# A change to a kernel

A Trainium2 kernel in Tile. Each change is traced through the code before it is run; then its result is given, and at the end why.

## The inputs

From the reference program:

~~~python
D_MODEL = 1024
BATCH = 1
SEQ = 512
DEPTH = 2
GROUP_WIDTH = D_MODEL // 4
MIX_WIDTH = 4 * GROUP_WIDTH
FOX_HEADS = 4
FOX_HEAD_DIM = GROUP_WIDTH // FOX_HEADS
Q_BLOCK = 128
GLA_HEADS = 4
GLA_DV = GROUP_WIDTH // GLA_HEADS
GLA_DK = GLA_DV // 2
GLA_GATE_RANK = 16
GLA_GATE_TAU = 16.0
GLA_CHUNK = 64
MLA_HEADS = 4
MLA_NOPE_DIM = 64
MLA_ROPE_DIM = 32
MLA_V_DIM = GROUP_WIDTH // MLA_HEADS
MLA_Q_LORA = 256
MLA_KV_LORA = 128
ROPE_THETA = 10000.0
SSM_D_INNER = GROUP_WIDTH
SSM_HEAD_DIM = 64
SSM_HEADS = SSM_D_INNER // SSM_HEAD_DIM
SSM_GROUPS = 2
SSM_STATE = 128
SSM_CONV = 4
SSM_CHUNK = 128
SSM_CONV_DIM = SSM_D_INNER + 2 * SSM_GROUPS * SSM_STATE
FFN_HIDDEN = -(-8 * D_MODEL // (3 * 256)) * 256
EPS = 1e-6
IN_COLS = sum(IN_SPLITS)
kernel_name = "hybrid_fox_gla_mla_ssd_block"
~~~

The reference program's inputs, by name, type and shape:

~~~text
x: float32 [1, 512, 1024]
positions: int32 [1, 512]
norm1: float32 [2, 1024]
w_in: float32 [2, 1024, 3000]
fox_f_bias: float32 [2, 4]
gla_gate_w2: float32 [2, 16, 128]
gla_gate_b: float32 [2, 128]
gla_out_norm: float32 [2, 64]
mla_q_norm: float32 [2, 256]
mla_w_uq: float32 [2, 256, 384]
mla_kv_norm: float32 [2, 128]
mla_w_ukv: float32 [2, 128, 512]
ssm_conv_w: float32 [2, 4, 768]
ssm_conv_b: float32 [2, 768]
ssm_dt_bias: float32 [2, 4]
ssm_A_log: float32 [2, 4]
ssm_D: float32 [2, 4]
ssm_norm: float32 [2, 256]
w_out: float32 [2, 1024, 1024]
norm2: float32 [2, 1024]
w_gate: float32 [2, 1024, 2816]
w_up: float32 [2, 1024, 2816]
w_down: float32 [2, 2816, 1024]
final_norm: float32 [1024]
~~~

## The kernel

This version passes the check below. Parts that the changes do not touch are left out, as marked.

~~~python
import numpy as np
import concourse.bass as bass
import concourse.tile as tile
from concourse import mybir
AF = mybir.ActivationFunctionType
ALU = mybir.AluOpType
F32 = mybir.dt.float32
F32R = mybir.dt.float32r
I32 = mybir.dt.int32
PSUM = bass.MemoryType.PSUM
P = 128
T = 512
NB = T // P
D = 1024
KC = D // P
HID = 2816
HC = HID // P
EPS = 1e-6
FQ, FK, FV, FF = 0, 256, 512, 768
GQ, GK, GV, GR, GG = 772, 900, 1028, 1284, 1540
MCQ, MCKV, MKR = 1556, 1812, 1940
SZ, SXBC, SDT = 1972, 2228, 2996
NEG = -1.0e30
TAU = 16.0
AHEAD = 2
RAWS, PARTS = 2, 3
LOOKAHEAD = 2
RATE_F, RATE_M, RATE_S, RATE_G = 2, 2, 1, 2
WARM = 7
ROPE_AT = 3
SECOND_HALF = 4
FIRST = """T0 T1 N0 A0 T2 N1 P00 B0 T3 N2 P01 Y0 P02 N3 T4 P03 A1 Y1 T5 P10 B1 N4 P11 P12 X2 P13 N5 Q0 T6 P04 P14 Q1 Q2
X3 N6 P05 P15 T7 Q3 Q4 W2 X4 N7 P06 P16 Q5 X5 Q6 P07 P17 Q7 X6 X7 W3 R0"""
ORDERED = {mybir.EngineType.PE, mybir.EngineType.DVE, mybir.EngineType.Activation}
FRONT_COLS = (GR, GR + 128, SZ, SZ + 128) + tuple(SXBC + 128 * j for j in range(6))
RINGS = dict(a=8, b=8, c=8, l=8, rg=2, m=2, gv=2, fv=2, as_=2, at=2, g=4, f=6)
ACT_SET = "natural_log_exp_and_others"
HID_PARTS = ((0, 8), (8, 15), (15, 22))
def _rope_inv():
    return np.float32(10000.0) ** (-(np.arange(16, dtype=np.float32) / np.float32(16.0)))
def _consts():
    c = np.zeros((P, 2), np.float32)
    d = np.arange(P) % 32
    c[:, 0] = _rope_inv()[d % 16]
    c[:, 1] = np.where(d < 16, -1.0, 1.0)
    return c
def _pieces():
    full = 6.283185307179586476925286766559
    rest, out = full, []
    for bits in (8, 8, 8, 24):
        m, e = np.frexp(rest)
        q = np.floor(m * 2.0 ** bits) / 2.0 ** bits * 2.0 ** e
        out.append(float(np.float32(q)))
        rest = rest - out[-1]
    return out
def trunk(tc, I, out, depth=2):
    nc = tc.nc
    PE, V, S, G = nc.tensor, nc.vector, nc.scalar, nc.gpsimd
    def blk(i, n=P):
        return slice(i * n, (i + 1) * n)
    from contextlib import ExitStack
    with ExitStack() as es:
        pool = lambda name, bufs=1, **k: es.enter_context(tc.tile_pool(name=name, bufs=bufs, **k))
        cp = pool("const")
        xp = pool("resid")
        ap = pool("act", bufs=8)
        wp = pool("weights", bufs=3)
        sp = pool("small", bufs=1)
        mp = pool("mix", bufs=1)
        pj = pool("psum_proj", bufs=2, space=PSUM)
        pm = pool("psum_mix", bufs=4, space=PSUM)
        pa = pool("psum_acc", bufs=2, space=PSUM)
        def ps_proj(name):
            return pj.tile([P, T], F32, tag="pj", name=name)
        def ps_mix(name):
            return pm.tile([P, T], F32, tag="pm", name=name)
        def ps_acc(name):
            return pa.tile([P, T], F32, tag="pa", name=name)
        def tmp(tag, name, cols=T, dt=F32, parts=P):
            return mp.tile([parts, cols], dt, tag=tag, bufs=RINGS[tag], name=name)
        xb = []
        def load_x(n):
            for k in range(len(xb), n):
                t = tmp("a", f"x_{k}")
                nc.sync.dma_start(t.rearrange("p (b c) -> p b c", b=NB),
                                  I["x"][0].rearrange("(b p) c -> p b c", p=P)[:, :, blk(k)])
                xb.append(t)
        load_x(2)
        prn = tmp("f", "prn", P, parts=16)
        nc.scalar.dma_start(prn, I["norm1"].rearrange("l (k p) -> (l k) p", p=P))
        pcn = cp.tile([P, 16], F32, name="pcn")
        pcv = cp.tile([P, 98], F32, name="pcv")
        col = lambda i: pcn[:, i:i + 1] if i < 16 else pcv[:, i - 16:i - 15]
        ones = cp.tile([P, P], F32, name="ones")
        V.memset(ones, 1.0)
        onec = ones[:, 0:1]
        ident = cp.tile([P, P], F32, name="ident")
        G.affine_select(ident, ones, pattern=[[-1, P]], compare_op=ALU.is_equal, fill=0.0, base=0,
                        channel_multiplier=1)
        pps = ps_mix("pps")
        for _ in range(WARM):
            PE.matmul(pps[:, P:2 * P], lhsT=ones, rhs=ones, start=True, stop=True)
        PE.transpose(pps[:, 0:16], prn, ident[0:16, 0:16])
        V.tensor_copy(pcn, pps[:, 0:16])
        S.preload_act_table_set(ACT_SET)
        tri = cp.tile([P, P], F32, name="tri")
        G.affine_select(tri, ones, pattern=[[1, P]], compare_op=ALU.is_ge, fill=0.0, base=0,
                        channel_multiplier=-1)
        zeros = tmp("f", "zeros", P)
        V.memset(zeros, 0.0)
        maskT = cp.tile([P, P], F32, name="maskT")
        G.affine_select(maskT, zeros, pattern=[[1, P]], compare_op=ALU.is_ge, fill=NEG, base=0,
                        channel_multiplier=-1)
        maskA = cp.tile([P, T], F32, name="maskA")
        V.memset(maskA, 0.0)
        G.affine_select(maskA[:, 384:512], zeros, pattern=[[-1, P]], compare_op=ALU.is_ge, fill=-NEG, base=0,
                        channel_multiplier=1)
        ones_h = cp.tile([P, P], F32, name="ones_h")
        V.memset(ones_h, 0.0)
        V.memset(ones_h[0:64, 0:64], 1.0)
        V.memset(ones_h[64:128, 64:128], 1.0)
        gmask = cp.tile([P, 64], I32, name="gmask")
        sel = cp.tile([40, 4, P], F32R, name="sel")
        def selectors():
            for half in range(2):
                V.tensor_copy(gmask[blk(half, 64)], tri[blk(half, 64), blk(half, 64)])
            for h in range(4):
                V.tensor_tensor(sel[:, h, :], ident[0:40, 4 + h:5 + h].broadcast_to((40, P)),
                                ident[0:40, 36 + h:37 + h].broadcast_to((40, P)), op=ALU.add)
        def load_vectors():
            prow = tmp("f", "prow", P)
            for r0, src in ((0, I["norm2"].rearrange("l (k p) -> (l k) p", p=P)),
                            (16, I["ssm_conv_w"].rearrange("l t (k p) -> (l t k) p", p=P)),
                            (64, I["ssm_conv_b"].rearrange("l (k p) -> (l k) p", p=P)),
                            (76, I["gla_gate_b"]),
                            (78, I["mla_q_norm"].rearrange("l (k p) -> (l k) p", p=P)),
# ... lines 137 to 146 left out
        bc = cp.tile([P, 2, 16], F32, name="bc")
        for i, nm in enumerate(("fox_f_bias", "ssm_dt_bias", "ssm_A_log", "ssm_D")):
            nc.gpsimd.dma_start(bc[:, :, 4 * i:4 * i + 4], I[nm].unsqueeze(0).broadcast_to((P, 2, 4)))
        rc = cp.tile([P, 2], F32, name="rc")
        dcol = cp.tile([P, 2, 2], F32, name="dcol")
        gsgn = cp.tile([P, 8], F32, name="gsgn")
        gbias = cp.tile([P, 2, 8], F32, name="gbias")
        gfac = cp.tile([P, 2, 8], F32, name="gfac")
        def gate_constants():
            V.memset(gsgn[:, 0:4], -1.0)
            V.memset(gsgn[:, 4:8], 1.0)
            V.tensor_tensor(gbias, bc[:, :, 0:8], gsgn.unsqueeze(1).broadcast_to((P, 2, 8)), op=ALU.mult)
            V.memset(gfac, -1.0)
            S.activation(gfac[:, :, 4:8], bc[:, :, 8:12], AF.Exp)
            V.tensor_scalar(gfac[:, :, 4:8], gfac[:, :, 4:8], -1.0, None, op0=ALU.mult)
            for c in range(2):
                for hh in range(2):
                    V.tensor_copy(dcol[blk(hh, 64), :, c:c + 1],
                                  bc[blk(hh, 64), :, 12 + 2 * c + hh:13 + 2 * c + hh])
        cs = cp.tile([P, T], F32, name="cs")
        def rope_angles():
            ang, kk, ab = tmp("g", "ang"), tmp("g", "kk"), tmp("g", "ab")
            posi = tmp("g", "posi", T, I32)
            nc.gpsimd.dma_start(posi, I["positions"].broadcast_to((P, T)))
            nc.gpsimd.dma_start(rc, I["rope_const"])
            V.tensor_copy(ang, posi)
            V.tensor_scalar(ang, ang, rc[:, 0:1], None, op0=ALU.mult)
            V.tensor_scalar(kk, ang, float(1.0 / (2.0 * np.pi)), 12582912.0, op0=ALU.mult, op1=ALU.add)
            V.tensor_scalar(kk, kk, -12582912.0, None, op0=ALU.add)
            for c in _pieces():
                V.scalar_tensor_tensor(ang, kk, -c, ang, op0=ALU.mult, op1=ALU.add)
            pi = float(np.nextafter(np.float32(np.pi), np.float32(0)))
            V.tensor_scalar(ang, ang, pi, -pi, op0=ALU.min, op1=ALU.max)
            V.scalar_tensor_tensor(ab, ang, -1.0, ang, op0=ALU.mult, op1=ALU.max)
            V.tensor_scalar(ab, ab, -1.0, float(np.pi / 2), op0=ALU.mult, op1=ALU.add)
            V.memset(cs[0:64], 1.0)
            return ang, ab
        def rope_tables(ang, ab):
            S.activation(cs[64:96], ab[64:96], AF.Sin)
            last = S.activation(cs[96:128], ang[96:128], AF.Sin)
            V.tensor_scalar(cs[96:128], cs[96:128], rc[96:128, 1:2], None, op0=ALU.mult)
            return last
        class Weights:
            def __init__(self):
                self.queue, self.loaded, self.ready, self.n = [], [], [], 0
            def add(self, load, nk, ncol, pack=None):
                self.queue.append((load, nk, ncol, pack))
            def load(self):
                load, nk, ncol, pack = self.queue.pop(0)
                i, n = self.n, nk * ncol
                self.n += 1
                raw = wp.tile([P, 1024], F32, tag="wr", bufs=RAWS, name=f"wr{i}")
                load(raw[:, :n].rearrange("p (k c) -> p k c", k=nk), raw)
                self.loaded.append((raw, i, nk, ncol, pack))
            def split(self, pieces=1):
                if not self.loaded:
                    self.load()
                raw, i, nk, ncol, pack = self.loaded.pop(0)
                n = nk * ncol
                h, lo = (wp.tile([P, 1024], F32R, tag=f"w{c}", bufs=PARTS, name=f"w{c}{i}") for c in "hl")
                if pack is None:
                    for c in (blk(j, n // pieces) for j in range(pieces)):
                        S.copy(h[:, c], raw[:, c])
                        V.tensor_tensor(lo[:, c], raw[:, c], h.bitcast(F32)[:, c], op=ALU.subtract)
                        yield h, lo
                else:
                    for dst, src in pack:
                        S.copy(dst(h), src(raw))
                        V.tensor_tensor(dst(lo), src(raw), dst(h.bitcast(F32)), op=ALU.subtract)
                    nk, ncol = pack_shape[nk, ncol]
                    n = nk * ncol
                self.ready.append(tuple(t[:, :n].rearrange("p (k c) -> p k c", k=nk) for t in (h, lo)))
            def prefetch(self, n):
                while (self.queue or self.loaded) and len(self.ready) < n:
                    for _ in self.split():
                        pass
            def get(self):
                self.prefetch(AHEAD + 1)
                return self.ready.pop(0)
        W = Weights()
        pack_shape = {(2, 384): (2, 512), (1, 512): (1, 512)}
        def add_block(*srcs):
            nk = sum(s.shape[0] for s in srcs) // P
            def load(v, raw):
                k = 0
                for s in srcs:
                    n = s.shape[0] // P
                    nc.sync.dma_start(v[:, k:k + n, :], s.rearrange("(k p) c -> p k c", p=P))
                    k += n
            W.add(load, nk, srcs[0].shape[1])
        def add_small(l):
            def load(v, raw):
                G.memset(raw, 0.0)
                w = I["w_in"][l].rearrange("(k p) c -> p k c", p=P)
                for dst, src, n in ((0, FF, 4), (4, SDT, 4), (32, GG, 16), (64, MKR, 32), (96, MKR + 16, 16),
                                    (112, MKR, 16)):
                    nc.sync.dma_start(v[:, :, dst:dst + n], w[:, :, src:src + n])
            W.add(load, KC, P)
        def add_mla(l):
            v8 = lambda t, n: t[:, :8 * n].rearrange("p (k c) -> p k c", k=8)
            cut = lambda a, n, w: (lambda t: v8(t, w)[:, :, a:a + n])
            W.add(lambda v, raw: nc.sync.dma_start(v, I["mla_w_uq"][l].rearrange("(k p) c -> p k c", p=P)), 2, 384,
                  [(cut(d0, n, 128), cut(s0, n, 96)) for d0, s0, n in ((0, 0, 96), (96, 80, 16), (112, 64, 16))])
            dst = lambda i: (lambda t: t[:, blk(i, 256)].rearrange("p (h c) -> p h c", h=4))
            src = lambda i: (lambda t: t[:, :512].rearrange("p (h c) -> p h c", h=4)[:, :, blk(i, 64)])
            W.add(lambda v, raw: nc.sync.dma_start(raw[:, :512], I["mla_w_ukv"][l]), 1, 512,
                  [(dst(i), src(i)) for i in range(2)])
        def layer_weights(l):
            win, wout = I["w_in"][l], I["w_out"][l]
            cols = lambda c0: add_block(win[:, c0:c0 + P])
            for c0 in FRONT_COLS[:2]:
                cols(c0)
            add_small(l)
            for c0 in FRONT_COLS[2:] + (FK, FQ):
                cols(c0)
            tok = lambda c0: (add_block(win[0:512, c0:c0 + 256]), add_block(win[512:1024, c0:c0 + 256]))
            tok(FV)
            for c0 in (FK + P, FQ + P, MCKV, MCQ, MCQ + P, GQ, GK):
                cols(c0)
            tok(GV)
            add_mla(l)
            for i in range(4):
                add_block(wout[768:1024, blk(i, 256)], wout[0:256, blk(i, 256)])
            for r0 in (256, 512):
                for i in range(2):
                    add_block(wout[r0:r0 + 256, blk(i, 512)])
            for j0, j1 in HID_PARTS:
                for j in range(j0, j1):
                    add_block(I["w_gate"][l][:, blk(j)])
                    add_block(I["w_up"][l][:, blk(j)])
                for m in range(KC):
                    add_block(I["w_down"][l, j0 * P:j1 * P, blk(m)])
        for l in range(depth):
            layer_weights(l)
        def prod(ps, w, act, c0=0, ks=None, t=slice(0, T), nk=None):
            wh, wl = w
            n = len(act) if ks is None else nk or KC
            for k in range(n) if ks is None else ks:
                ah, al = (a[:, t] for a in act[k])
                PE.matmul(ps, lhsT=wh[:, k, c0:c0 + P], rhs=ah, start=k == 0, stop=False)
                PE.matmul(ps, lhsT=wl[:, k, c0:c0 + P], rhs=ah, start=False, stop=False)
                last = PE.matmul(ps, lhsT=wh[:, k, c0:c0 + P], rhs=al, start=False, stop=k == n - 1)
            return last
        def prod_tok(ps, parts, b):
            n = len(parts)
            for k, ((ah, al), wh, wl) in enumerate(parts):
                PE.matmul(ps, lhsT=ah[:, blk(b)], rhs=wh, start=k == 0, stop=False)
                PE.matmul(ps, lhsT=ah[:, blk(b)], rhs=wl, start=False, stop=False)
                PE.matmul(ps, lhsT=al[:, blk(b)], rhs=wh, start=False, stop=k == n - 1)
        def rsqrt(ps, n, tag, name, r=None):
            v, t = tmp(tag, f"{name}v"), tmp(tag, f"{name}t")
            r = tmp(tag, f"{name}r") if r is None else r
            V.tensor_scalar(v, ps, 1.0 / n, EPS, op0=ALU.mult, op1=ALU.add)
            S.activation(t, v, AF.Ln)
            S.activation(r, t, AF.Exp, scale=-0.5)
            S.activation(t, r, AF.Square)
            V.scalar_tensor_tensor(v, t, -0.5, v, op0=ALU.mult, op1=ALU.mult)
            V.scalar_tensor_tensor(r, v, 1.5, r, op0=ALU.add, op1=ALU.mult)
            return r
        def rsqrt_col(src, name, n=NB):
            v, t = (sp.tile([P, n], F32, tag=f"rc{i}", name=f"{name}{i}") for i in "vt")
            r = sp.tile([P, n], F32, tag="rcr", bufs=2, name=f"{name}c")
            V.tensor_scalar(v, src, 1.0 / D, EPS, op0=ALU.mult, op1=ALU.add)
            S.activation(t, v, AF.Ln)
            S.activation(r, t, AF.Exp, scale=-0.5)
            V.tensor_tensor(t, r, r, op=ALU.mult)
            V.scalar_tensor_tensor(v, t, -0.5, v, op0=ALU.mult, op1=ALU.mult)
            V.scalar_tensor_tensor(r, v, 1.5, r, op0=ALU.add, op1=ALU.mult)
            return r
        class Norm:
            def __init__(self, g0, name):
                self.g0, self.name, self.act = g0, name, []
            def chunk(self, k, src=None):
                name, g = self.name, col(self.g0 + k)
                src = xT[k] if src is None else src
                ah = ap.tile([P, T], F32R, tag="ah", name=f"{name}h{k}")
                al = ap.tile([P, T], F32R, tag="al", name=f"{name}l{k}")
                high = S.activation(ah, src, AF.Copy, scale=g)
                V.scalar_tensor_tensor(al, src, g, ah.bitcast(F32), op0=ALU.mult, op1=ALU.subtract)
                self.act.append((ah, al))
                return high
            def square(self, k):
                if k == 0:
                    self.acc = tmp("g", f"{self.name}acc")
                    S.activation(self.acc, xT[k], AF.Square)
                else:
                    sq = tmp("f", f"{self.name}q{k}")
                    S.activation(sq, xT[k], AF.Square)
                    (V if k == KC - 1 else G).tensor_tensor(self.acc, self.acc, sq, op=ALU.add)
            def columns(self):
                self.ps = ps_mix(f"{self.name}ms")
                for b in range(NB):
                    PE.matmul(self.ps[:, b:b + 1], lhsT=self.acc[:, blk(b)], rhs=onec, start=True, stop=True)
                self.col = rsqrt_col(self.ps[:, 0:4], self.name)
            def spread(self):
                dg = tmp("f", f"{self.name}dg")
                V.tensor_tensor(dg.rearrange("p (b t) -> p b t", b=NB), ident.unsqueeze(1).broadcast_to((P, NB, P)),
                                self.col.unsqueeze(2).broadcast_to((P, NB, P)), op=ALU.mult)
                ps = ps_mix(f"{self.name}sp")
                PE.matmul(ps, lhsT=ones, rhs=dg, start=True, stop=True)
                r = sp.tile([P, T], F32, tag="rn", name=f"{self.name}r")
                S.copy(r, ps)
                return r
            def first_two(self, pa_, pb_, split=KC - 1, with_col=True):
                wa, wb = W.get(), W.get()
                for ks in (range(split), range(split, KC)):
                    for ps, w in ((pa_, wa), (pb_, wb)):
                        last = prod(ps, w, self.act, ks=ks)
                with tc.issue_after(last.ins):
                    if with_col:
                        self.columns()
                        return self.spread()
                    ps = ps_mix(f"{self.name}ms")
                    PE.matmul(ps, lhsT=ones, rhs=self.acc, start=True, stop=True)
                    return rsqrt(ps, D, "f", self.name, sp.tile([P, T], F32, tag="rn", name=f"{self.name}r"))
        def mix_tile(name):
            return tmp("m", f"{name}mix")
        def mix_operand(src, name):
            h = ap.tile([P, T], F32R, tag="ah", name=f"{name}mh")
            lo = ap.tile([P, T], F32R, tag="al", name=f"{name}ml")
            S.copy(h, src)
            V.tensor_tensor(lo, src, h.bitcast(F32), op=ALU.subtract)
            return h, lo
        def joint_gates(l, sm, res):
            ps = ps_mix(f"jg{l}")
            for b in range(NB):
                PE.transpose(ps[:, 8 * b:8 * b + 8], sm[0:8, blk(b)], ident[0:8, 0:8])
            j = lambda nm: sp.tile([P, 4, 8], F32, tag=f"j{nm}", name=f"j{nm}{l}")
            f2 = lambda t: t.rearrange("p b c -> p (b c)")
            bcast = lambda t: t.unsqueeze(1).broadcast_to((P, 4, 8))
            y, e, s, s2, p, spl, a, csum, tot = (j(n) for n in ("y", "e", "s", "q", "p", "sp", "a", "cs", "tot"))
            V.tensor_tensor(y, ps[:, 0:32].rearrange("p (b c) -> p b c", b=4), bcast(gsgn), op=ALU.mult)
            V.tensor_tensor(y, y, bcast(gbias[:, l, :]), op=ALU.add)
            V.scalar_tensor_tensor(e, y, -1.0, y, op0=ALU.mult, op1=ALU.max)
            S.activation(e, e, AF.Exp, scale=-1.0)
            V.tensor_scalar(s, e, 2.0, None, op0=ALU.add)
            V.reciprocal(s, s)
            V.tensor_tensor(s, e, s, op=ALU.mult)
            V.tensor_tensor(s2, s, s, op=ALU.mult)
            V.tensor_scalar(p, s2, 2.0 / 17, None, op0=ALU.mult)
            for k in range(7, 0, -1):
                V.scalar_tensor_tensor(p, p, 2.0 / (2 * k + 1), s2, op0=ALU.add, op1=ALU.mult)
            V.scalar_tensor_tensor(p, p, 2.0, s, op0=ALU.add, op1=ALU.mult)
            V.scalar_tensor_tensor(spl, y, 0.0, p, op0=ALU.max, op1=ALU.add)
            V.tensor_tensor(a, spl, bcast(gfac[:, l, :]), op=ALU.mult)
            yield
            pc_ = ps_mix(f"jc{l}")
            PE.matmul(pc_[:, 0:32], lhsT=tri, rhs=f2(a), start=True, stop=True)
            PE.matmul(pc_[:, 32:64], lhsT=ones, rhs=f2(a), start=True, stop=True)
            V.tensor_copy(f2(csum), pc_[:, 0:32])
            V.tensor_copy(f2(tot), pc_[:, 32:64])
            pre = sp.tile([P, 3, 4], F32, tag="jpre", name=f"jpre{l}")
            V.tensor_copy(pre[:, 0, :], tot[:, 0, 0:4])
            for b in (1, 2):
                V.tensor_tensor(pre[:, b, :], pre[:, b - 1, :], tot[:, b, 0:4], op=ALU.add)
            V.tensor_tensor(csum[:, 1:4, 0:4], csum[:, 1:4, 0:4], pre, op=ALU.add)
            yield
            pr = ps_mix(f"jr{l}")
            for b in range(NB):
                PE.transpose(pr[0:8, blk(b)], csum[:, b, :], ident)
            rows = sm[0:8]
            S.copy(rows, pr[0:8, :])
            rr = sp.tile([40, T], F32R, tag="jrr", name=f"jrr{l}")
            G.memset(rr.bitcast(F32), 0.0)
            V.tensor_copy(rr[0:8], rows)
            V.tensor_tensor(rr[32:40], rows, rr.bitcast(F32)[0:8], op=ALU.subtract)
            ncs = sp.tile([P, 4, 4], F32, tag="jn", name=f"jn{l}")
            V.tensor_scalar(ncs, csum[:, :, 4:8], -1.0, None, op0=ALU.mult)
            dec = sp.tile([P, 4, 4], F32, tag="jd", name=f"jd{l}")
            V.tensor_tensor(dec, ncs, tot[:, :, 4:8], op=ALU.add)
            res.update(rr=rr, spl=spl, ncs=ncs, dec=dec, tot=tot)
        def ssm(l, fr, g_, res):
            rr, spl, ncs, dec, tot = (g_[n] for n in ("rr", "spl", "ncs", "dec", "tot"))
            z, xs, Bm, Cm = fr[0:2], fr[2:4], fr[4:6], fr[6:8]
            S.activation(dec, dec, AF.Exp)
            V.tensor_tensor(dec, dec, spl[:, :, 4:8], op=ALU.mult)
            etot = sp.tile([P, 4, 4], F32, tag="jet", name=f"jet{l}")
# ... lines 424 to 443 left out
            for b in range(3):
# ... lines 445 to 448 left out
                if b == 0:
                    V.tensor_copy(sv[0], ps[:, 0:256])
                else:
                    for h in range(4):
                        V.scalar_tensor_tensor(sv[b][:, blk(h, 64)], sv[b - 1][:, blk(h, 64)], etot[:, b, h:h + 1],
                                               ps[:, blk(h, 64)], op0=ALU.mult, op1=ALU.add)
            yield
            for g in range(2):
# ... lines 457 to 462 left out
                for hh in range(2):
# ... lines 464 to 478 left out
                    for b in range(NB):
                        PE.matmul(ys[:, blk(b)], lhsT=xdt[b // 2][:, blk(4 * (b % 2) + h, 64)], rhs=w[:, b, :],
                                  start=True, stop=not b)
                        if b:
                            PE.matmul(ys[:, blk(b)], lhsT=sv[b - 1][:, blk(h, 64)], rhs=ce[:, blk(b - 1)],
                                      start=False, stop=True)
                t = mix_tile(f"ssm{l}_{g}")
                V.scalar_tensor_tensor(t, xs[g], dcol[:, l, g:g + 1], y, op0=ALU.mult, op1=ALU.add)
# ... lines 487 to 495 left out
        def gla_gate(l, sm, res):
            w2 = sp.tile([48, P], F32, tag="w2", name=f"w2{l}")
# ... lines 498 to 514 left out
        def gla(l, q, k, v, rg, Gc, res):
# ... lines 516 to 524 left out
            eg = sp.tile([P, 8], F32, tag="geg", name=f"geg{l}")
# ... lines 526 to 529 left out
            for b in range(NB):
                PE.transpose(pk[:, blk(b)], ek[:, blk(b)], ident)
            kt = tmp("at", f"gkt{l}")
            S.copy(kt, pk)
            d, e32 = tmp("g", f"gd{l}"), tmp("g", f"ge32{l}")
# ... lines 535 to 542 left out
            def roles(h):
                qs, ks = (tmp("a", f"{nm}{l}_{h}", parts=96) for nm in ("gqs", "gks"))
                a = 32 * h
                first = lambda t, a: c8(t[a:a + 32])[:, :, 0:32]
                second = lambda t, a: c8(t[a:a + 32])[:, :, 32:64]
                for t, src, ed, half in ((qs, q, eqd, second), (ks, k, ekd, first)):
                    G.memset(t, 0.0)
                    V.tensor_tensor(half(t, 0), half(src, a), half(e32, a), op=ALU.mult)
                    V.tensor_tensor(first(t, 32), first(src, a), first(ed, a), op=ALU.mult)
                    V.tensor_tensor(second(t, 64), second(src, a), second(ed, a), op=ALU.mult)
                return qs, ks
            st = [None]
            for c in range(7):
# ... lines 556 to 560 left out
                s = mp.tile([P, 64], F32, tag=f"gst{c}", name=f"gst{l}_{c}")
                if c:
                    V.scalar_tensor_tensor(s, st[-1], eg[:, c:c + 1], ps[:, 0:64], op0=ALU.mult, op1=ALU.add)
                else:
                    V.tensor_copy(s, ps[:, 0:64])
                st.append(s)
                if c % 2:
                    yield
            for pr in range(2):
                o = ps_acc(f"go{l}_{pr}")
                for hh in range(2):
# ... lines 572 to 574 left out
                    for c in range(8):
                        hp = 64 * (c % 2)
                        PE.matmul(pt[hp:hp + 64, blk(c // 2, 64)], lhsT=ks[:, blk(c, 64)], rhs=qs[:, blk(c, 64)],
                                  start=True, stop=True)
                    at = tmp("at", f"gat{l}_{h}")
                    G.memset(at, 0.0)
                    at = at.rearrange("p (b i) -> p b i", b=4)
                    for hf in range(2):
                        sl = blk(hf, 64)
                        V.copy_predicated(at[sl, :, sl], gmask[sl].unsqueeze(1).broadcast_to((64, 4, 64)),
                                          pt[sl, 0:256].rearrange("p (c i) -> p c i", c=4))
                    yield
                    for b in range(NB):
                        PE.matmul(o[blk(hh, 64), blk(b)], lhsT=v[b // 2][:, blk(4 * (b % 2) + h, 64)], rhs=at[:, b, :],
                                  start=True, stop=False, skip_group_check=True)
                        for c in (2 * b, 2 * b + 1):
                            if c:
                                PE.matmul(o[blk(hh, 64), blk(c, 64)], lhsT=st[c][blk(h, 32), :],
                                          rhs=eq[blk(h, 32), blk(c, 64)], start=False, stop=True, skip_group_check=True)
                sq = tmp("c", f"gsq{l}_{pr}")
                S.activation(sq, o, AF.Square)
# ... lines 596 to 599 left out
                V.scalar_tensor_tensor(sq, o, col(112 + l), rn, op0=ALU.mult, op1=ALU.mult)
                G.tensor_tensor(rg[pr], sq, rg[pr], op=ALU.mult)
                res.append(rg[pr])
        def attention(l, nm, terms, v, res):
            def front(h, qb):
                n, u = (qb + 1) * P, f"{nm}{l}_{h}_{qb}"
                ps = ps_mix(f"s{u}")
                for i, (q, k, d) in enumerate(terms[h]):
                    PE.matmul(ps[:, :n], lhsT=q[:d, blk(qb)], rhs=k[:d, :n], start=i == 0, stop=i == len(terms[h]) - 1)
                s = tmp("as_", f"as{u}")
                mx = sp.tile([P, 2], F32, tag="amx", bufs=8, name=f"mx{u}")
                V.tensor_tensor_reduce(s[:, :n], ps[:, :n], maskA[:, T - n:], 1.0, 3.0e38, ALU.add, ALU.min,
# ... lines 612 to 614 left out
                V.tensor_scalar(s[:, :n], s[:, :n], mx[:, 1:2], None, op0=ALU.mult)
                return s
            def back(h, qb, s, o):
                n, u = (qb + 1) * P, f"{nm}{l}_{h}_{qb}"
                pt = ps_mix(f"pt{u}")
                for kb in range(qb + 1):
                    PE.transpose(pt[:, blk(kb)], s[:, blk(kb)], ident)
                t = tmp("at", f"at{u}")
                S.copy(t[:, :n], pt[:, :n])
                for kb in range(qb + 1):
                    PE.matmul(o[blk(h % 2, 64), blk(qb)], lhsT=v[kb // 2][:, blk(4 * (kb % 2) + h, 64)],
                              rhs=t[:, blk(kb)], start=kb == 0, stop=kb == qb)
# ... lines 627 to 641 left out
        def latents(l, nm, chunks, g0, res):
# ... lines 643 to 654 left out
            for i, c in enumerate(chunks):
                V.scalar_tensor_tensor(c, c, col(g0 + i), rn, op0=ALU.mult, op1=ALU.mult)
                h = tmp("l", f"m{nm}h{l}_{i}", dt=F32R)
                lo = tmp("l", f"m{nm}l{l}_{i}", dt=F32R)
                S.copy(h, c)
                V.tensor_tensor(lo, c, h.bitcast(F32), op=ALU.subtract)
                res.append((h, lo))
        def last_part(us):
            acc, xg, banks = tmp("g", "nfacc"), [], {}
            def feature(m, ps, t):
                V.tensor_tensor(xT[m][:, t], xT[m][:, t], ps[:, t], op=ALU.add)
                V.tensor_scalar(xg[m][:, t], xT[m][:, t], col(104 + m), None, op0=ALU.mult)
                sq = tmp("f", f"nfq{m}") if m else acc
                S.activation(sq[:, t], xT[m][:, t], AF.Square)
                if m:
                    (G if m < KC - 2 else V).tensor_tensor(acc[:, t], acc[:, t], sq[:, t], op=ALU.add)
            def turn(b, m, bank=None):
                if (b, m // 4) not in banks:
                    banks[b, m // 4] = bank(f"fo{b}_{m // 4}")
                PE.transpose(banks[b, m // 4][:, blk(m % 4)], xg[m][:, blk(b)], ident)
            pair = []
            for m in range(KC):
                xg.append(ap.tile([P, T], F32, tag="ah", name=f"xg{m}"))
# ... lines 678 to 683 left out
                for b in range(2):
                    turn(b, m, ps_acc if m >= 4 else ps_mix)
            def part(i, half, ks):
                m, ps, w = pair[i]
                t = blk(half, 256)
                last = prod(ps[:, t], w, us, ks=ks, t=t, nk=len(us))
                if ks[-1] == len(us) - 1:
                    feature(m, ps, t)
                return last
            def finish(half):
                bs = range(2 * half, 2 * half + 2)
                for m in range(KC) if half else (6, 7):
                    for b in bs:
                        turn(b, m, ps_proj if m >= 4 else ps_mix)
                ps = ps_mix(f"fms{half}")
                for b in bs:
                    PE.matmul(ps[:, b % 2:b % 2 + 1], lhsT=acc[:, blk(b)], rhs=onec, start=True, stop=True)
                rc = rsqrt_col(ps[:, 0:2], f"nf{half}", 2)
                for h in range(2):
                    for b in bs:
                        o = tmp("c", f"foo{b}_{h}")
                        if b % 2:
                            V.tensor_scalar(o, banks[b, h], rc[:, b % 2:b % 2 + 1], None, op0=ALU.mult)
                        else:
                            S.activation(o, banks[b, h], AF.Copy, scale=rc[:, b % 2:b % 2 + 1])
                        nc.sync.dma_start(out[0, blk(b), blk(h, T)], o)
# ... lines 710 to 719 left out
            def __init__(self):
                self.act = []
            def start(self, gen, rate=1):
                self.act.append((gen, rate))
            def step(self):
                for item in list(self.act):
                    for _ in range(item[1]):
                        if next(item[0], self) is self:
                            self.act.remove(item)
                            break
            def drain(self, *gens):
                while any(g in [a[0] for a in self.act] for g in gens):
                    self.step()
        R = Runner()
        xT = [xp.tile([P, T], F32, name=f"xT{k}") for k in range(KC)]
# ... lines 735 to 742 left out
        def first(op):
            k = int(op[-1])
            if op[0] == "T":
                xps.append((ps_acc if k % 2 else ps_proj)(f"xt_{k}"))
                for b in range(NB):
                    PE.transpose(xps[k][:, blk(b)], xb[k][:, blk(b)], ident)
# ... lines 749 to 765 left out
            elif op[0] == "R":
                ssq = cp.tile([P, NB], F32, name="ssq")
                V.tensor_reduce(ssq, acc.rearrange("p (b c) -> p b c", b=NB), axis=mybir.AxisListType.X, op=ALU.add)
                norm.col = rsqrt_col(ssq, "n1_0")
            elif op[0] == "Q":
                sq = tmp("f", f"xq{k}") if k else acc
                S.activation(sq, xb[k], AF.Square)
                if k:
                    return G.tensor_tensor(acc, acc, sq, op=ALU.add)
        with tc.manual_schedule(engines=ORDERED):
            squares = None
# ... lines 777 to 782 left out
        for l in range(depth):
# ... lines 784 to 790 left out
            sm = sp.tile([P, T], F32, tag="sm", name=f"sm{l}")
            V.tensor_tensor(sm, ps, r, op=ALU.mult)
            gates = {}
            R.start(joint_gates(l, sm, gates))
            rg, fr = [], []
            for j in range(10):
                if j < 2:
                    ps = ps2[j]
                else:
                    ps = ps_proj(f"ft{l}_{j}")
                    prod(ps, W.get(), act)
                a = tmp("f", f"fa{l}_{j}")
                if j < 4:
                    front = V.tensor_tensor(a, ps, r, op=ALU.mult)
                    if l == 0 and j == ROPE_AT:
                        with tc.issue_after(front.ins), tc.issue_after(squares.ins):
                            angles = rope_angles()
                else:
                    c = tmp("f", f"cv{l}_{j}")
                    V.tensor_tensor(c, ps, r, op=ALU.mult)
                    wc = lambda t: col(32 + l * 24 + t * 6 + j - 4)
                    S.activation(a, c, AF.Identity, scale=wc(3), bias=col(80 + l * 6 + j - 4))
                    for n in (1, 2, 3):
                        V.scalar_tensor_tensor(a[:, n:], c[:, :T - n], wc(3 - n), a[:, n:], op0=ALU.mult, op1=ALU.add)
                o = tmp("rg" if j < 2 else "a", f"fo{l}_{j}")
                silu = S.activation(o, a, AF.Silu)
                (rg if j < 2 else fr).append(o)
                R.step()
            with tc.issue_after(silu.ins):
# ... lines 820 to 825 left out
            def behind(gen):
                for i in range(99):
                    with tc.issue_after(silu.ins):
                        if next(gen, gen) is gen:
                            return
                    yield
            g_s = behind(ssm(l, fr, gates, mix_a["s"]))
            R.start(g_s, RATE_S)
            R.step()
            def plain(tag, name, scale=1.0):
                ps = ps_proj(f"{name}{l}")
                prod(ps, W.get(), act)
                t = tmp(tag, f"{name}t{l}")
                V.scalar_tensor_tensor(t, ps, scale, r, op0=ALU.mult, op1=ALU.mult)
                R.step()
                return t
            def tokens(tag):
                v = [tmp(tag, f"{tag}{l}_{i}") for i in range(2)]
                ws = [W.get(), W.get()]
                parts = [(act[k], ws[k // 4][0][:, k % 4, :], ws[k // 4][1][:, k % 4, :]) for k in range(KC)]
                for b in range(NB):
                    ps = ps_proj(f"{tag}p{l}_{b}")[:, 0:256]
                    prod_tok(ps, parts, b)
                    S.activation(v[b // 2][:, blk(b % 2, 256)], ps, AF.Copy, scale=rcol[:, b:b + 1])
                    if b % 2:
                        R.step()
                return v
            rr = gates["rr"]
            f_terms = []
            mix_f, mix_m = [], []
            for c in range(2):
                hold = {}
                for nm, scale, one, row in (("k", 1.0, -1.0, 66), ("q", -0.125, 1.0, 64)):
                    ps = ps_proj(f"f{nm}p{l}_{c}")
                    prod(ps, W.get(), act)
                    for hh in range(2):
                        h, sl = 2 * c + hh, blk(hh, 64)
                        t = tmp("f", f"f{nm}t{l}_{h}", parts=64)
                        a, b = (tmp("cb"[c], f"f{nm}{i}{l}_{h}", dt=F32R, parts=n) for i, n in (("a", P), ("b", 68)))
                        V.scalar_tensor_tensor(t, ps[sl], scale, r[sl], op0=ALU.mult, op1=ALU.mult)
                        S.copy(a[0:64], t)
                        lo, again = (b[0:64], a[64:128]) if nm == "k" else (a[64:128], b[0:64])
                        V.tensor_tensor(lo, t, a.bitcast(F32)[0:64], op=ALU.subtract)
                        S.copy(again, t)
                        G.memset(b.bitcast(F32)[64:68], one)
# ... lines 871 to 875 left out
                if c == 0:
                    fv = tokens("fv")
                    g_f = attention(l, "f", f_terms, fv, mix_f)
                    R.start(g_f, RATE_F)
            lat = {"k": [], "q": []}
# ... lines 881 to 888 left out
            gk = plain("a", "gk")
            gv = tokens("gv")
            g_g = gla(l, gq, gk, gv, rg, Gl[0], mix_a["g"])
            R.start(g_g, RATE_G)
            R.drain(*g_lat)
# ... lines 894 to 942 left out
            for nm, ops in (("g", mix_g), ("m", mix_m)):
                if nm == "m":
                    R.drain(g_m)
                for i in range(2):
                    w = W.get()
                    for c in range(4):
                        m = 4 * i + c
                        ps = (ps_mix if nm == "m" else ps_proj)(f"o{nm}{l}_{m}")
                        prod(ps, w, ops, c0=c * P)
                        V.tensor_tensor(xT[m], xT[m], ps, op=ALU.add)
                        R.step()
                        if nm == "m":
                            norm2.chunk(m)
                            norm2.square(m)
            act = norm2.act
            last_layer = l == depth - 1
            norm = None if last_layer else Norm((l + 1) * 8, f"n1_{l + 1}")
            r = None
            for j0, j1 in HID_PARTS:
                us = []
                for j in range(j0, j1):
                    pg, pu = ps_proj(f"g{l}_{j}"), ps_mix(f"u{l}_{j}")
                    if r is None:
                        r = norm2.first_two(pg, pu, with_col=False)
                    else:
                        prod(pg, W.get(), act)
                    t, s = tmp("f", f"ft{l}_{j}"), tmp("f", f"fs{l}_{j}")
                    V.tensor_tensor(t, pg, r, op=ALU.mult)
                    silu = S.activation(s, t, AF.Silu)
                    G.tensor_tensor(s, s, r, op=ALU.mult)
                    if j:
                        prod(pu, W.get(), act)
                    V.tensor_tensor(t, pu, s, op=ALU.mult)
                    uh, ul = tmp("a", f"uh{l}_{j}", dt=F32R), tmp("b", f"ul{l}_{j}", dt=F32R)
                    S.copy(uh, t)
                    V.tensor_tensor(ul, t, uh.bitcast(F32), op=ALU.subtract)
                    us.append((uh, ul))
                if j1 == HC:
                    with tc.issue_after(silu.ins):
                        S.preload_act_table_set(ACT_SET)
                if j1 == HC and last_layer:
                    last_part(us)
                    continue
                for m in range(KC):
                    ps = ps_proj(f"d{l}_{j0}_{m}")
                    prod(ps, W.get(), us)
                    V.tensor_tensor(xT[m], xT[m], ps, op=ALU.add)
                    if j1 == HC:
                        norm.chunk(m)
                        norm.square(m)
_INS = ["x", "positions", "norm1", "w_in", "fox_f_bias", "gla_gate_w2", "gla_gate_b", "gla_out_norm",
        "mla_q_norm", "mla_w_uq", "mla_kv_norm", "mla_w_ukv", "ssm_conv_w", "ssm_conv_b", "ssm_dt_bias",
        "ssm_A_log", "ssm_D", "ssm_norm", "w_out", "norm2", "w_gate", "w_up", "w_down", "final_norm"]
def kernel(**inputs):
    import concourse.bacc as bacc
    from concourse.bass_utils import run_bass_kernel_spmd
    nc = bacc.Bacc("TRN2", target_bir_lowering=False, num_devices=1)
    arrays = {f"in_{n}_dram": np.ascontiguousarray(inputs[n]) for n in _INS}
    arrays["in_rope_const_dram"] = _consts()
    I = {}
    for n in _INS + ["rope_const"]:
        a = arrays[f"in_{n}_dram"]
        I[n] = nc.dram_tensor(f"in_{n}_dram", a.shape, mybir.dt.from_np(a.dtype), kind="ExternalInput").ap()
    out = nc.dram_tensor("out_0_dram", (1, T, D), F32, kind="ExternalOutput").ap()
    with tile.TileContext(nc) as tc:
        trunk(tc, I, out)
    r = run_bass_kernel_spmd(nc, [arrays], core_ids=[0])
    return r.results[0]["out_0_dram"]
~~~

## The check

Each version is built for the chip and then run in the instruction-level simulator with its race detector on. The run must end, and the outputs must be finite and agree with the reference within bounds. A version can fail by a data race, a semaphore race, a deadlock, NaN or inf, wrong values, a read of memory that it has not written, or a refusal by the build. The simulator fills memory that was never written with NaN and refuses most reads of bytes that still belong to an earlier tile. Tile gives a tile its slot at its first write; tiles of one tag take their slots in the order in which the code first writes them, while other ready work may be reordered; a deadlock over slots is found when the kernel is built.

## Change 1, to the kernel above

~~~diff
--- before.py
+++ after.py
@@ -33,7 +33,8 @@
 X3 N6 P05 P15 T7 Q3 Q4 W2 X4 N7 P06 P16 Q5 X5 Q6 P07 P17 Q7 X6 X7 W3 R0"""
 ORDERED = {mybir.EngineType.PE, mybir.EngineType.DVE, mybir.EngineType.Activation}
 FRONT_COLS = (GR, GR + 128, SZ, SZ + 128) + tuple(SXBC + 128 * j for j in range(6))
-RINGS = dict(a=8, b=8, c=8, l=8, rg=2, m=2, gv=2, fv=2, as_=2, at=2, g=4, f=6)
+RINGS = dict(a=8, b=8, c=8, l=8, rg=2, m=2, gv=2, fv=2, as_=2, at=2, g=4, f=5)
+STAGGERED = "ab"
 ACT_SET = "natural_log_exp_and_others"
 HID_PARTS = ((0, 8), (8, 15), (15, 22))
 def _rope_inv():
@@ -77,7 +78,9 @@
         def ps_acc(name):
             return pa.tile([P, T], F32, tag="pa", name=name)
         def tmp(tag, name, cols=T, dt=F32, parts=P):
-            return mp.tile([parts, cols], dt, tag=tag, bufs=RINGS[tag], name=name)
+            wide = cols + 8 if tag in STAGGERED and cols == T else cols
+            t = mp.tile([parts, wide], dt, tag=tag, bufs=RINGS[tag], name=name)
+            return t[:, 0:cols] if wide != cols else t
         xb = []
         def load_x(n):
             for k in range(len(xb), n):
@@ -203,7 +206,7 @@
                     self.load()
                 raw, i, nk, ncol, pack = self.loaded.pop(0)
                 n = nk * ncol
-                h, lo = (wp.tile([P, 1024], F32R, tag=f"w{c}", bufs=PARTS, name=f"w{c}{i}") for c in "hl")
+                h, lo = (wp.tile([P, 1032], F32R, tag=f"w{c}", bufs=PARTS, name=f"w{c}{i}") for c in "hl")
                 if pack is None:
                     for c in (blk(j, n // pieces) for j in range(pieces)):
                         S.copy(h[:, c], raw[:, c])
@@ -319,8 +322,8 @@
             def chunk(self, k, src=None):
                 name, g = self.name, col(self.g0 + k)
                 src = xT[k] if src is None else src
-                ah = ap.tile([P, T], F32R, tag="ah", name=f"{name}h{k}")
-                al = ap.tile([P, T], F32R, tag="al", name=f"{name}l{k}")
+                ah = ap.tile([P, T + 8], F32R, tag="ah", name=f"{name}h{k}")[:, 0:T]
+                al = ap.tile([P, T + 8], F32R, tag="al", name=f"{name}l{k}")[:, 0:T]
                 high = S.activation(ah, src, AF.Copy, scale=g)
                 V.scalar_tensor_tensor(al, src, g, ah.bitcast(F32), op0=ALU.mult, op1=ALU.subtract)
                 self.act.append((ah, al))
@@ -362,8 +365,8 @@
         def mix_tile(name):
             return tmp("m", f"{name}mix")
         def mix_operand(src, name):
-            h = ap.tile([P, T], F32R, tag="ah", name=f"{name}mh")
-            lo = ap.tile([P, T], F32R, tag="al", name=f"{name}ml")
+            h = ap.tile([P, T + 8], F32R, tag="ah", name=f"{name}mh")[:, 0:T]
+            lo = ap.tile([P, T + 8], F32R, tag="al", name=f"{name}ml")[:, 0:T]
             S.copy(h, src)
             V.tensor_tensor(lo, src, h.bitcast(F32), op=ALU.subtract)
             return h, lo
~~~

### Trace

1. The diff, hunk by hunk:
 - `RINGS`: `f` goes from 6 to 5 slots. `STAGGERED = "ab"` is new.
 - `tmp`: for a tag in `STAGGERED` with `cols == T`, the tile becomes 520 columns and `t[:, 0:cols]` is returned. Tags `a` and `b`, eight slots each.
 - `split`: tags `wh` and `wl` are 1032 columns wide, three slots each.
 - `chunk`: tags `ah` and `al` are 520 columns wide, sliced to 512.
 - `mix_operand`: the same two tags, the same slice.
 No semaphore, PSUM bank or matmul flag is written differently.

2. Which tags meet `tag in STAGGERED`? It is a substring test on `"ab"`. Testing the `RINGS` keys: `a` and `b` match. `as_`, `at`, `c`, `l`, `rg`, `m`, `gv`, `fv`, `g` and `f` do not occur inside `"ab"`. The call `tmp("cb"[c], ...)` passes `"c"` for c=0 and `"b"` for c=1, so the fox operands of heads 2 and 3 are padded and those of heads 0 and 1 are not. Tags `a`, `b` and `c` each stay uniform in width.

3. Space per partition. Eight columns of 4 bytes are 32 bytes. `a` and `b`: 16 × 32 = 512 bytes. `wh` and `wl`: 6 × 32 = 192. `ah` and `al`: 16 × 32 = 512. The growth is 1216 bytes; one `f` slot gives back 512 × 4 = 2048. The net is 832 bytes less, so a kernel that fitted still fits. 2080 and 4128 are multiples of 32, so the padding stays aligned.

4. Is every returned slice usable where a whole tile was used? In `load_x`, `t.rearrange("p (b c) -> p b c", b=NB)` now acts on 512 of 520 columns: the free dimension has step 1 and 512 = 4 × 128, while the partition step is 520. Splitting a free dimension needs no relation to the row pitch. The DMA destination keeps dim 0 as the 128 partitions and never steps a partition later, so the SBUF rule on dim 0 in the Trainium skill holds.

5. Does anything merge partitions with columns, or columns across a pad? The merging view is `f2`, applied to the `j...` tiles of `sp`, not to a padded tag. `first` and `second` in `roles` split `c8(t[a:a+32])`, again inside 512 columns: 8 chunks of 64. `G.memset(t, 0.0)` there writes all 512 visible columns of 96 partitions, so matmuls reading `ks[:, blk(7, 64)]` stop at column 511. The pads are neither read nor written in the printed lines.

6. Bitcasts. `ah.bitcast(F32)`, `h.bitcast(F32)` and `uh.bitcast(F32)` now act on a slice. The dtype stays 4 bytes wide, so offset and steps do not change: partition step 520, column step 1. `b.bitcast(F32)[64:68]` then takes four partitions by dim 0. The passing code slices after a bitcast; the reverse order differs only in which view is built first. `ps_proj(...)[:, 0:256]` already keeps only a slice of a new tile, and its first write comes through that slice, so dropping the whole-tile name is an existing form.

7. Mixed shapes in one tag. `xg.append(ap.tile([P, T], F32, tag="ah", ...))` in `last_part` still asks for 512 columns under `ah`. Slots are sized to the largest tile of the tag, 2080 bytes, and the request needs 2048. It writes and reads by its own tile pitch.

8. The weight tiles at 1032. Copies cover `blk(j, n // pieces)` with n at most 1024. `t[:, :n].rearrange("p (k c) -> p k c", k=nk)` cuts to n first: for example k=8, c=128, or 2 × 512. For packed `add_mla`, `v8` takes `t[:, :8 * n]`: n=128 for the destination gives 1024, n=96 for the source gives 768; `t[:, blk(i, 256)]` ends at 512. A rearrange of the full 1032 would give 129 columns per k, so the consumers of `yield h, lo` matter. `prefetch` ignores them. The other consumer lies in `first`, partly left out, and is not guessed at.

9. Engine legality. The padded tiles are SBUF operands with unit column step. The start of each slice is column 0, so it is aligned to 4 bytes. Start partitions are unchanged, so quadrants of Vector inputs do not move. TensorE reads `rhs=ah` of 512 columns, within the 512-column limit. For the 4-byte copies and scalar operations the perf mode depends on the outer dimension's parity, which stays even.

10. The ring `f` with five slots. Can a first write wait on a release that needs that same write? Front loop at j=4: `fa` and `cv` are allocated; `cv` ends at the third `V.scalar_tensor_tensor`, `fa` ends at `silu`. In the order written that is two live tiles. j=0 to 3 have one each. j=9 again has two. The `R.step()` after each trip advances `joint_gates`, which uses `sp` tiles.

11. The setup. `prn` ends at its transpose, `zeros` at the second `affine_select`, and `prow` is filled in `load_vectors`, partly left out. With the `Q` squares, `sq` ends at `G.tensor_tensor(acc, acc, sq, ...)`, written in the same branch. Even with all three setup tiles live plus one square, four slots suffice. The `issue_after(squares.ins)` on `rope_angles` holds no `f` tiles, and the squares do not need the front loop's result in the printed lines.

12. `first_two` with `with_col=False`: `rsqrt(ps, D, "f", ...)` receives r from `sp`, so it takes v and t from `f`, two slots. They end before `V.tensor_tensor(t, pg, r, ...)` reads r. Then `ft` and `fs` take two. At j=0 at most four are in play. A middle trip j=10: `ft10`, `fs10`, while `ft9` may still feed `ul9`; that is at most a wait on earlier work. At j=21 it is the same, and afterwards each `nfq{m}` ends at its own add.

13. The fox heads take one `f` tile each for k and for q, ended by `S.copy(again, t)` in the same trip. `spread` takes one `dg`, ended by its matmul. `Norm.square` takes one per k after k=0, ended by its add. No printed `f` tile is held across a `yield`.

14. The part that cannot be counted: `ssm`, `latents`, `gla_gate`, `gla` and the lines that create the latent chunks are partly left out. `latents` keeps `chunks` until its last printed loop and uses an `rn`. If both came from `f`, two or three chunks plus three tiles could reach five or six live tiles. The printed lines do not name those tags, so neither a fault nor its absence follows.

15. Ordering. A reused `f` slot gives a wait earlier in time but over the same kind of dependency; Tile produces the semaphores for it, and no manual increment exists to miscount. Values are unaffected, since the same elements pass through the same instructions.

16. Weighing: padding is consistent in all printed views, and space shrinks. The riskiest new access is the `bitcast` and `rearrange` on the sliced 520-column tiles, closed by `t[:, 0:cols]` exposing exactly 512 unit-step columns. The risk that remains is a slot deadlock on `f` from unprinted holders, ranked above an unprinted full-width rearrange of a weight tile. Printed demand on `f` peaks at about four, so the forecast is a pass.

Verdict before the run: it passes the check (chance of passing: 70 in 100).

### Result

The version deadlocked.

~~~text
DeadlockException: Deadlock detected!
Tile mrk0r_1596 (needed by I-1599, InstActivation from kernel.py::304) is waiting for a slot of tag 'f' of pool 'mix' (bufs=5); all of that tag's slots are held by mckvt0_1353, mcq0t0_1454, mcq1t0_1536, mrk0t_1595, mrk0v_1594.
Tile gekd0_1996 (needed by I-1999, InstActivation from kernel.py::544) is waiting for a slot of tag 'g' of pool 'mix' (bufs=4); all of that tag's slots are held by gd20_1994, ge320_1990, gek0_1973, geqd0_1995.
Tile gqs0_3_2265 (needed by I-2267, InstMemset from kernel.py::552) is waiting for a slot of tag 'a' of pool 'mix' (bufs=8); all of that tag's slots are held by gks0_0_2092, gks0_1_2153, gks0_2_2232, gkt0_1708, gqs0_0_2091, gqs0_1_2152, gqs0_2_2231, gqt0_1634.
Tile wh27_2049 (needed by I-2051, InstTensorCopy from kernel.py::212) is waiting for a slot of tag 'wh' of pool 'weights' (bufs=3); all of that tag's slots are held by wh24_1763, wh25_1773, wh26_1950.
Tile wr29_2373 (needed by I-2374, InstDMACopy from kernel.py::237) is waiting for a slot of tag 'wr' of pool 'weights' (bufs=2); all of that tag's slots are held by wr27_2046, wr28_2196.
If the tiles on a line above must be live at the same time, raise bufs= for their tag or give some of them another tag.
  line 1010, in kernel: with tile.TileContext(nc) as tc:
~~~

## Trying a fix

Step 14 left this open; the message settles it. `mrk0r_1596` waits for an `f` slot while `mckvt0`, `mcq0t0`, `mcq1t0`, `mrk0v` and `mrk0t` hold all five. `latents` still multiplies the chunks by `rn`, and `rsqrt` asks for v, t and r together: three plus three is six, which `f=5` no longer gives. The `g`, `a`, `wh` and `wr` lines name tags whose slot counts did not change, so they are likely downstream. A repair must supply a sixth slot or need only five. Printed SBUF tiles of the passing kernel total about 212608 of about 212,800 bytes, so `f=6` beside 1216 bytes of padding likely does not fit. Computing `rsqrt` in two tiles keeps both the padding and `f=5`.

~~~diff
--- before.py
+++ after.py
@@ -298,11 +298,11 @@
                 PE.matmul(ps, lhsT=al[:, blk(b)], rhs=wh, start=False, stop=k == n - 1)
         def rsqrt(ps, n, tag, name, r=None):
-            v, t = tmp(tag, f"{name}v"), tmp(tag, f"{name}t")
+            v = tmp(tag, f"{name}v")
             r = tmp(tag, f"{name}r") if r is None else r
             V.tensor_scalar(v, ps, 1.0 / n, EPS, op0=ALU.mult, op1=ALU.add)
-            S.activation(t, v, AF.Ln)
-            S.activation(r, t, AF.Exp, scale=-0.5)
-            S.activation(t, r, AF.Square)
-            V.scalar_tensor_tensor(v, t, -0.5, v, op0=ALU.mult, op1=ALU.mult)
+            S.activation(r, v, AF.Ln)
+            S.activation(r, r, AF.Exp, scale=-0.5)
+            V.scalar_tensor_tensor(v, r, -0.5, v, op0=ALU.mult, op1=ALU.mult)
+            V.tensor_tensor(v, v, r, op=ALU.mult)
             V.scalar_tensor_tensor(r, v, 1.5, r, op0=ALU.add, op1=ALU.mult)
             return r
~~~

Three chunks plus v and r make five, the size of the ring. The product -0.5·r·v·r replaces -0.5·r²·v, so the Newton step is the same up to fp32 rounding, and no space is added. A tile passed in as r is first written one activation earlier, after all its old readers in program order. The remaining risk is a left-out holder, such as one in `ssm`, that needs six `f` slots without `rsqrt`; a pass is the likelier outcome. Chance of passing: 80 in 100.

The patched version read memory that it had not written, or went out of bounds.

~~~text
RuntimeError: Attempt to read data for sbuf tensor wh0_178 (id: 46) accessed memory that's partially uninitialized
~~~

### A second try, on top of the first

The run shows the slot deadlock gone; a second fault that it hid now shows. The read of `wh0_178` touches columns never written. The change made `wh` and `wl` 1032 columns wide, yet unlike `tmp`, `chunk` and `mix_operand` it hands the whole tile out of `split` by `yield h, lo`. The copies write `n = 8 * 128 = 1024` columns. The consumer in `first` is left out; likely it views the whole tile as eight chunks, as step 8 feared. Then 1032 / 8 = 129, so chunk k starts at 129k: chunk 1 is columns 129 to 256 instead of 128 to 255, and chunk 7 reaches 1030, past the last written column, 1023. A repair can hand out 1024 columns; slicing where the tiles are made covers every consumer and keeps the padding.

~~~diff
--- before.py
+++ after.py
@@ -207,5 +207,5 @@
                 raw, i, nk, ncol, pack = self.loaded.pop(0)
                 n = nk * ncol
-                h, lo = (wp.tile([P, 1032], F32R, tag=f"w{c}", bufs=PARTS, name=f"w{c}{i}") for c in "hl")
+                h, lo = (wp.tile([P, 1032], F32R, tag=f"w{c}", bufs=PARTS, name=f"w{c}{i}")[:, 0:1024] for c in "hl")
                 if pack is None:
                     for c in (blk(j, n // pieces) for j in range(pieces)):
~~~

Every user of `h` and `lo` now sees 1024 columns, as in the passing kernel, so a view with k=8 has 128 columns per chunk, all of them written. The slots stay 1032 wide and space does not change. The bitcast of a slice has the same form as `ah.bitcast(F32)`, which the build already accepted. What remains is a third hidden fault, or the rounding of the two-tile `rsqrt` against the bounds; both seem small. Chance of passing: 91 in 100.

The patched version passed the check.

The run passes, so the ring `f` holds with five slots and the sliced weight tiles read only written columns; it was not run on a chip. The patch cures both faults for the check and keeps padding and `f=5`. It gives up the old rounding in `rsqrt` and moves the squaring from ScalarE to VectorE. That `latents` and `first` act as described rests on left-out lines. With 129 columns each, chunk 1 would be columns 129 to 257 and chunk 7 would end at 1031; the ends 256 and 1030 in the second try are those of a read of the first 128 columns of a chunk.

## Why change 1 failed

The rule for the first fault: when a first write waits for a slot of a tag, and all holders of that tag's slots can end only after that write, no order of instructions exists. Here `v` and `t` could end only after `S.activation(r, t, AF.Exp, scale=-0.5)` had written `r`, and `mckvt0` only after the `rn` of its own call was done. By their names, `mcq0t0` and `mcq1t0` wait for the `rn` of the other call of `latents`, whose tiles of `f` come later still. Before the change, `f=6` met that demand exactly. The chunks' tag and the call in `latents` are left out; the message and the passing run bear the count out.

The rule for the second fault: a view that splits a whole tile into a fixed number of chunks takes its chunk width from the tile's width. Before the change the weight tiles were exactly 1024 columns wide, so where `n` is 1024 a whole-tile view and a view cut to `n` agreed. That `first` takes such a view is likely; the passing run with `[:, 0:1024]` agrees with it.

On a chip. The build stops while the instructions are being ordered, so no program exists and nothing reaches a chip.

The trace in hindsight. Step 14 rightly counted five or six live tiles for the case that the chunks and `rn` come from `f`, and left the case open because the tags are not printed. Step 16 set that count aside for a printed peak of "about four" and forecast a pass, which was false. That the upper count equals the old `f=6` exactly should have weighed heavily against a cut by one.

Step 12 counted only the call that passes `r` from `sp`, the cheaper use.

Step 8 named the second fault's arithmetic, 129 columns per k, and left it open because the consumer was not printed; step 16 then ranked it low. Step 15 was false in saying that values are unaffected because the same elements pass through the same instructions: the run after the first try read unwritten columns of a weight tile. `split` was the one padded place that handed out its whole tile, which should have weighed more.

The space sums of step 3 stand: 1216 bytes added, 2048 returned.

To carry over. When a ring loses a slot, count the live tiles of that tag where a helper allocates several from a tag its caller chooses, and add every other tile of the tag that cannot end before the helper's last first write, whether the caller or other unfinished work still reads it. If that sum exceeds the new count, the cut deadlocks. When a tile is padded, hand out only its old width, or cut to that width before every view that splits the tile and every use of the whole tile.
